# A change to a kernel

A Trainium2 kernel in raw Bass. Each change is traced through the code before it is run; then its result is given, and at the end why.

## The inputs

From the reference program:

~~~python
D_MODEL = 1024
BATCH = 1
SEQ = 256
DEPTH = 1
BLOCK = 128
EPS = 1e-6
MLA_HEADS = 8
MLA_NOPE = 64
MLA_ROPE = 32
MLA_V = 64
MLA_KV_RANK = 256
ROPE_THETA = 10000.0
DIL_PATTERNS = ((128, 1), (512, 4), (2048, 16))
N_DIL_GROUPS = 3
DIL_HEADS = 8
DIL_HEAD_DIM = 64
N_EXPERT_GROUPS = 4
EXPERTS_PER_GROUP = 8
N_EXPERTS = N_EXPERT_GROUPS * EXPERTS_PER_GROUP
TOP_K_EXPERT = 2
D_FF_EXPERT = 256
MLA_Q_COLS = MLA_HEADS * (MLA_NOPE + MLA_ROPE)
DIL_COLS = 3 * N_DIL_GROUPS * DIL_HEADS * DIL_HEAD_DIM
GATE_COLS = 2 * D_MODEL
IN_COLS = MLA_Q_COLS + MLA_KV_RANK + MLA_ROPE + DIL_COLS + GATE_COLS
DEPTH_2 = 2
HEAD_DIM = 128
MOBA_HEADS = 4
RET_HEADS = 4
MOBA_BLOCK = 256
MOBA_TOPK = 3
MOBA_QCHUNK = 32
RET_CHUNK = 128
CONV_WIDTH = 3
PEER_HEADS = 8
PEER_NKEYS = 128
PEER_NEXPERTS = PEER_NKEYS * PEER_NKEYS
PEER_TOPK = 16
PEER_DKEY = 256
PEER_TOKCHUNK = 128
N_EVEN = (DEPTH_2 + 1) // 2
N_ODD = DEPTH_2 // 2
MOBA_W = MOBA_HEADS * HEAD_DIM
RET_W = RET_HEADS * HEAD_DIM
def setup_inputs(seed=0):
    out = dict(first_inputs(seed))
    for name, value in second_inputs(seed + 1).items():
        if name != "x":
            out[name + "_2"] = value
    return out
def setup_inputs(seed=0):
    import zlib
    import numpy as np
    out = dict(_drawn_inputs(seed))
    spreads = {}
    factors = {'b_gate': 8.0,
     'q_norm_mla': 5.386,
     'k_norm_mla': 4.509,
     'q_norm_dil': 8.0,
     'b_router_group': 24.736,
     'b_router_expert': 3.621,
     'norm_ffn_2': 5.43,
     'final_norm_2': 8.004}
    for name, (base, spread) in spreads.items():
        noise = np.random.default_rng([zlib.crc32(name.encode()), seed]).standard_normal(out[name].shape)
        drawn = base * np.exp(spread * noise) if base else spread * noise
        out[name] = jnp.asarray(drawn.astype(out[name].dtype))
    for name, factor in factors.items():
        out[name] = (out[name] * factor).astype(out[name].dtype)
    return out
~~~

## The kernel

This version passes the check below. Parts that the changes do not touch are left out, as marked.

~~~python
from contextlib import ExitStack
import numpy as np
import concourse.bass as bass
from concourse import mybir
P = 128
F32 = mybir.dt.float32
I32 = mybir.dt.int32
U32 = mybir.dt.uint32
ALU = mybir.AluOpType
ACT = mybir.ActivationFunctionType
X = mybir.AxisListType.X
EPS = 1e-6
NEG = -1e30
T = 256
D = 1024
NSLOT = 6
# ... lines 17 to 19 left out
AR = 28672
H = 64
NX = 11
# ... lines 23 to 28 left out
        self.sem, self.n, self.now, self.plan = sem, 0, {}, None
    def up(self, *names, by=1):
        self.n += by
        for name in names:
            self.now[name] = self.n
        return by
    def mark(self, name):
        self.now[name] = self.n
    def at(self, name):
        return self.now.get(name, 1) if self.plan is None else self.plan[name]
    def restart(self):
        self.plan, self.now, self.n = self.now, {}, 0
class Table:
    def __init__(self, missing):
        self.missing, self.now, self.plan = missing, {}, None
# ... lines 44 to 50 left out
        self.plan, self.now = self.now, {}
# ... lines 52 to 62 left out
def build(nc, a, out):
    ctx = ExitStack()
    with ctx:
# ... lines 66 to 74 left out
        pe, ve, ac, po = signal("s_pe_done"), signal("s_dve_done"), signal("s_act_done"), signal("s_pool_done")
        landed = [signal(f"s_slot_landed{i}") for i in range(NSLOT + NX)]
        got = {}
        def fetched(name):
            if name not in got:
                got[name] = signal("s_got_" + name)
            return got[name]
        slot_of, spent = table(0), table((pe.sem, 1))
        emptied = table((ve.sem, 1))
        x = sb("x", [P, 2, D])
        xn = sb("xn", [P, 2, D])
        hT = sb("hT", [P, 8, T])
        ring = sb("ring", [P, NSLOT, 2048])
# ... lines 88 to 90 left out
        arena = sb("arena", [P, AR])
        vecs = sb("vecs", [P, 848])
        pos_i = sb("pos_i", [P, 2], I32)
        cm = sb("causal", [P, 384])[:, :]
        banks = ctx.enter_context(nc.psum_tensor("banks", [P, 8, 512], F32))
        smallp = [0]
        def sm(*shape):
            n = int(np.prod(shape))
            v = small[:, smallp[0]:smallp[0] + n]
            smallp[0] += n
            assert smallp[0] <= 2560
            if len(shape) == 2:
                v = v.rearrange("p (a b) -> p a b", a=shape[0])
            if len(shape) == 3:
                v = v.rearrange("p (a b c) -> p a b c", a=shape[0], b=shape[1])
            return v
# ... lines 107 to 110 left out
        class Rings:
# ... lines 112 to 116 left out
            def take(self, name, hold=False):
                while self.bank % 8 in self.held:
                    self.bank += 1
                b = self.bank % 8
                self.bank += 1
                if hold:
                    self.held.add(b)
                before, self.owner[b] = self.owner[b], name
                bank_of[name] = b
                return b, before
            def drop(self, name):
                self.held.discard(bank_of[name])
# ... lines 129 to 138 left out
        bank_of = table(0)
        rings = Rings()
# ... lines 141 to 147 left out
        Pj = arena[:, 0:2 * 7712].rearrange("p (c n) -> p c n", c=2)
        off = 2 * 7712
        qd = arena[:, off:off + 3072].rearrange("p (j t) -> p j t", t=T)
        kd = arena[:, off + 3072:off + 6144].rearrange("p (j t) -> p j t", t=T)
        off += 6144
        Bm = arena[:, off:off + 3 * 128 + 3 * 256]
# ... lines 154 to 171 stand in the diff
        qT = qd[0:96, 0:8, :]
        kT = kd[0:96, 0:8, :]
        nckv = vecs[:, 0:256]
        scratch = gain[:, 0, :]
        rb = sm(36)
        rw = sm(8, 36)
        iota32, ids, iota128, ones, tri, tri32 = sm(36), sm(4), sm(P), sm(P), sm(P), sm(32)
        i32 = iota32[:, 0:32]
        posf, ang, kk_, sn, cs = sm(2), sm(2, 16), sm(2, 16), sm(2, 16), sm(2, 16)
        ssq = sm(2, 24)
        ssc = sm(2)
# ... lines 183 to 188 stand in the diff
        tops, hid = sm(2, 128), sm(2, 128)
        top3 = tops.rearrange("p c (h k) -> p c h k", h=8)
        hid3 = hid.rearrange("p c (h k) -> p c h k", h=8)
        gz = sm(4)
        def past(e, mark, *of):
            for s in of:
                if s.at(mark):
                    e.wait_ge(s.sem, s.at(mark))
        def chain(e, s):
            if s.n:
                e.wait_ge(s.sem, s.n)
# ... lines 200 to 209 left out
        def used(name):
            spent[name] = (pe.sem, pe.n)
        def parts(n, kn):
            per = min(max(1, 2048 // n), 4 if n == 512 else 8)
            return [(k, min(per, kn - k)) for k in range(0, kn, per)]
        def load_tiles(e, name, w, c0, n, kn=8):
# ... lines 216 to 238 left out
        def take(name, hold=False):
            b, before = take_plain(name, hold)
            bank_before[name] = before
            return b, before
        rings.take = take
        def product(e, name, c0, n, lhs, kn=8):
            for k, m in parts(n, kn):
                product_part(e, name, c0, n, lhs, k, m, kn)
# ... lines 247 to 262 left out
        def turn(e, name, blocks):
            b, before = rings.take(name)
            if before is not None:
                e.wait_ge(*emptied[before])
            m = blocks[0].shape[1]
            for i, s in enumerate(blocks):
                r = e.transpose(banks[0:m, b, i * P:(i + 1) * P], s, ident[:, :])
            r.then_inc(pe.sem, pe.up(name))
        def act_unload(e, name, dst, src):
            e.wait_ge(pe.sem, pe.at(name))
            e.copy(dst, src).then_inc(ac.sem, ac.up(name))
            emptied[name] = (ac.sem, ac.n)
        def dve_unload(e, name, dst, src):
            e.wait_ge(pe.sem, pe.at(name))
            e.tensor_copy(dst, src).then_inc(ve.sem, ve.up(name))
            emptied[name] = (ve.sem, ve.n)
        def turned(name, m, n):
            return banks[0:m, bank_of[name], 0:n * P].rearrange("p (k c) -> p k c", k=n)
        def gain_fetch(e, n):
            g = fetched("gain_" + n)
            e.dma_start(gain[:, gain_of[n], :], row(gain_src[n], D)).then_inc(g.sem, g.up("all", by=16))
        def act_square(e, n, c):
            e.activation(xn[:, c, :], x[:, c, :], ACT.Square,
                         accum_out=ssn[n][:, c:c + 1]).then_inc(ac.sem, ac.up(("sq", n, c)))
        def dve_mean(e, s, m, name):
            e.tensor_scalar(s, s, 1.0 / m, EPS, ALU.mult, ALU.add).then_inc(ve.sem, ve.up(name))
# ... lines 289 to 294 left out
            e.wait_ge(ac.sem, ac.at(("sq", n, c)))
            dve_mean(e, ssn[n][:, c:c + 1], D, ("ms", n, c))
            dve_normed(e, n, c)
        def dve_normed(e, n, c):
            g = fetched("gain_" + n)
            e.wait_ge(g.sem, g.at("all"))
            e.wait_ge(po.sem, po.at(("ms", n, c)))
            e.scalar_tensor_tensor(xn[:, c, :], x[:, c, :], ssn[n][:, c:c + 1], gain[:, gain_of[n], :],
                                   ALU.mult, ALU.mult).then_inc(ve.sem, ve.up(("xn", n, c)))
        def pe_turn_chunk(e, n, c, src):
            for k in (0, 4):
                turn(e, ("hT", n, c, k), [src[:, (k + i) * P:(k + i + 1) * P] for i in range(4)])
# ... lines 307 to 310 left out
        def await_hT(e, n, c):
            e.wait_ge(ac.sem, ac.at(("hT", n, c, 0)))
            e.wait_ge(ve.sem, ve.at(("hT", n, c, 4)))
        def sp_residual(e, n, w):
# ... lines 315 to 321 stand in the diff
                if before is not None:
                    e.wait_ge(*emptied[before])
                for k in (0, 4):
                    s = slot_of[("res" + n, c0, k)]
                    wt = ring[:, s, :].rearrange("p (k c) -> p k c", k=4)
                    e.wait_ge(landed[s].sem, landed[s].at(("res" + n, c0, k)))
                    for i in range(4):
                        r = e.matmul(banks[:, b, :], lhs[:, k + i, c * P:(c + 1) * P], wt[:, i, :],
                                     start=(k + i == 0), stop=(k + i == 7))
                    r.then_inc(pe.sem, pe.up(name))
                    if c == 1:
# ... lines 333 to 339 stand in the diff
            a2 = half(1, 0)
            rings.drop(a2)
            e.wait_ge(ve.sem, ve.at(("xn", n, 0)))
            pe_turn_chunk(e, n, 0, xn[:, 0, :])
            mid0(e)
            a3 = half(1, 512)
            mid1(e)
            rings.drop(a3)
            e.wait_ge(ve.sem, ve.at(("xn", n, 1)))
            pe_turn_chunk(e, n, 1, xn[:, 1, :])
        def dve_residual(e, n, mid0, mid1):
            def add(c, c0):
                name = ("res" + n, c0, "c", c)
                v = x[:, c, c0:c0 + 512]
                e.wait_ge(pe.sem, pe.at(name))
                e.tensor_tensor(v, v, banks[:, bank_of[name], :], ALU.add).then_inc(ve.sem, ve.up(name))
                emptied[name] = (ve.sem, ve.n)
# ... lines 357 to 393 left out
        def blocks_of(job):
            return sum(p[2] for p in job["parts"]) // P
# ... lines 396 to 413 left out
                    e.wait_ge(ac.sem, ac.at((tag, "exp", n - 1)))
# ... lines 415 to 420 left out
                    e.wait_ge(ac.sem, ac.at((tag, "T", n - 2, 4 * ((m - 1) // 4))))
# ... lines 422 to 429 left out
        def dve_attend(e, tag, jobs, fills, fill, norm):
            E, _ = attend_at[tag]
# ... lines 432 to 436 left out
                        e.wait_ge(pe.sem, pe.at((tag, "E", n - 3)))
# ... lines 438 to 447 left out
                    e.tensor_scalar(mx[:, i, 1:2], mx[:, i, 0:1], -job["scale"], None,
                                    ALU.mult).then_inc(ve.sem, ve.up((tag, "mx", n)))
# ... lines 450 to 452 left out
        def act_attend(e, tag, jobs, fills, fill):
            E, PT = attend_at[tag]
            for n in range(len(jobs) + 2):
                if n < len(jobs):
                    job, i = jobs[n], n % 3
                    ev = E[:, i, 0:P * blocks_of(job)]
                    e.wait_ge(ve.sem, ve.at((tag, "mx", n)))
                    e.activation(ev, ev, ACT.Exp, bias=mx[:, i, 1:2], scale=job["scale"],
                                 accum_out=den[:, job["dcol"]:job["dcol"] + 1]).then_inc(ac.sem, ac.up((tag, "exp", n)))
                fill(e, fills(n))
                if 1 <= n <= len(jobs):
# ... lines 464 to 466 left out
                    for j in range(0, m, 4):
                        w_ = min(4, m - j)
# ... lines 469 to 471 left out
        def dve_normalise(e, tag, c, n, dst, h, dh):
            name = (tag, "o", c)
            e.wait_ge(ac.sem, ac.at((tag, "exp", n)))
            chain(e, ve)
            e.reciprocal(rden[:, 0:h], den[:, 8 * c:8 * c + h]).then_inc(ve.sem, ve.up())
            e.wait_ge(pe.sem, pe.at((tag, "v", n)))
            e.wait_ge(ve.sem, ve.n)
            e.tensor_tensor(dst.rearrange("p (h n) -> p h n", h=h),
# ... lines 480 to 489 stand in the diff
        FILL = [(1056 + 512 * j, half) for j in (0, 3, 6, 1, 4, 7, 2, 5, 8) for half in (0, 1)]
        FILL += [(5664 + 512 * j, half) for j in range(4) for half in (0, 1)]
        def filler(step):
            at = [0]
            def fill(e, n):
                for _ in range(n):
                    if at[0] < len(FILL):
                        step(e, *FILL[at[0]])
                        at[0] += 1
# ... lines 499 to 510 left out
        def dve_fill_step(e, c0, half):
            if half and c0 >= 5664:
                bt = tile(e, ("bias", c0), 0)[:, 0:512]
                for c in range(2):
                    name = ("in", c0, c)
                    e.wait_ge(pe.sem, pe.at(name))
                    e.tensor_tensor(Pj[:, c, c0:c0 + 512], banks[:, bank_of[name], 0:512], bt,
# ... lines 518 to 532 stand in the diff
                bo = 0 if c == 0 else 384
                dil_jobs.append(dict(
                    c=c, parts=[(qd[p0:p0 + 64, 4 * g + h // 2, c * P:(c + 1) * P],
# ... lines 536 to 554 stand in the diff
                e.dma_start(x[:, c, :], a["x"][0][c * P:(c + 1) * P, :]).then_inc(g.sem, g.up("all", by=16))
            g = fetched("ident")
            e.dma_start(ident[:, :], a["c_ident"]).then_inc(g.sem, g.up("all", by=16))
            fill = filler(sp_fill_step)
# ... lines 559 to 565 left out
                load_tiles(e, "o_mla", kview(a["w_o_mla"][0]), c0, 512, 4)
            for c0 in (0, 512):
                load_tiles(e, "o_dil", kview(a["w_o_dil"][0]), c0, 512, 4)
        def tensor_first(e):
            e.wait_ge(fetched("ident").sem, fetched("ident").at("all"))
            fill = filler(pe_fill_step)
            def turn_in(c):
                e.wait_ge(ve.sem, ve.at(("xn", "attn", c)))
# ... lines 574 to 593 left out
            for c in range(2):
                e.wait_ge(ve.sem, ve.at(("rope", "q", c)))
# ... lines 596 to 598 left out
            for c in range(2):
                e.wait_ge(ve.sem, ve.at(("rope", "k", c)))
                for hh in (0, 4):
# ... lines 602 to 632 stand in the diff
            e.wait_ge(ac.sem, ac.at(("hsq", tag)))
            e.tensor_reduce(ss, sq, X, ALU.add).then_inc(ve.sem, ve.up())
            e.wait_ge(ve.sem, ve.n)
            dve_mean(e, ss, n, ("hms", tag))
            e.wait_ge(po.sem, po.at(("hms", tag)))
            e.tensor_tensor(v, v, ss.unsqueeze(2).to_broadcast([P, h, n]), ALU.mult).then_inc(ve.sem, ve.up())
            e.wait_ge(ve.sem, ve.n)
            e.tensor_tensor(v, v, g, ALU.mult).then_inc(ve.sem, ve.up())
        def dve_rope(e, v, c_, s_, half, tmp, name):
            h = v.shape[1]
            a1, a2 = v[:, :, 0:half], v[:, :, half:2 * half]
# ... lines 644 to 680 left out
        def vector_first(e):
# ... lines 682 to 685 left out
            fill = filler(dve_fill_step)
# ... lines 687 to 703 left out
            e.wait_ge(fetched("kn_mla").sem, fetched("kn_mla").at("all"))
            e.wait_ge(ac.sem, ac.at(("ukv", 512, 1)))
            e.wait_ge(ac.sem, ac.at(("in", 1024, 0)))
            for c in range(2):
                e.tensor_copy(K[:, c, :, 0:64], kv4[:, c, :, 0:64]).then_inc(ve.sem, ve.up())
                e.tensor_copy(K[:, c, :, 64:96],
                              Pj[:, c, 1024:1056].unsqueeze(1).to_broadcast([P, 8, 32])).then_inc(ve.sem, ve.up(("K", c)))
                e.wait_ge(ve.sem, ve.n)
                dve_headnorm(e, ("k", c), K[:, c, :, :], ssq[:, c, 0:8],
                             vecs[:, 352:448].unsqueeze(1).to_broadcast([P, 8, 96]), 96)
# ... lines 714 to 757 stand in the diff
                    e.wait_ge(pe.sem, pe.at(name))
                    e.tensor_tensor(g, g, banks[:, bank_of[name], :], ALU.mult).then_inc(ve.sem, ve.up(name))
# ... lines 760 to 764 left out
        def scalar_first(e):
            gain_fetch(e, "attn")
            for c in range(2):
                e.wait_ge(fetched(f"x{c}").sem, fetched(f"x{c}").at("all"))
# ... lines 769 to 774 left out
                            row(a[src].rearrange("l g d -> (l g d)"), 192)).then_inc(g.sem, g.up("all", by=16))
            gain_fetch(e, "ffn")
            fill = filler(act_fill_step)
# ... lines 778 to 782 left out
            e.wait_ge(pe.sem, pe.at(("hT", "attn", 1, 4)))
            e.wait_ge(ac.sem, ac.at(("in", 512, 0)))
            e.wait_ge(ve.sem, ve.at(("in", 512, 1)))
            for c in range(2):
                e.activation(xn[:, c, 0:256], Pj[:, c, 768:1024], ACT.Square,
                             accum_out=ssc[:, c:c + 1]).then_inc(ac.sem, ac.up(("sqc", c)))
# ... lines 789 to 794 left out
            e.wait_ge(ve.sem, ve.at(("xn", "attn", 1)))
# ... lines 796 to 799 left out
                    e.wait_ge(ve.sem, ve.at(("rope", "q", 0)))
# ... lines 801 to 809 left out
            for c in range(2):
                for hh in (0, 4):
                    act_unload(e, ("qT", c, hh), qT[:, hh:hh + 4, c * P:(c + 1) * P], turned(("qT", c, hh), 96, 4))
            fill(e, 1)
            for c in range(2):
# ... lines 815 to 848 stand in the diff
            e.memset(mhalf, -0.5).then_inc(po.sem, po.up())
            e.wait_ge(po.sem, po.n)
            for c in range(2):
                pool_norm(e, "attn", c)
            e.wait_ge(fetched("x1").sem, fetched("x1").at("all"))
            def bring(name, dst, src):
                g = fetched(name)
                e.dma_start(dst, src).then_inc(g.sem, g.up("all", by=16))
# ... lines 857 to 886 left out
        at = [0]
# ... lines 888 to 909 left out
        both = place(5 * D)
# ... lines 911 to 916 left out
        more = place((NX - 2) * 2048).rearrange("p (i n) -> p i n", i=NX - 2)
# ... lines 918 to 973 left out
            def up(n):
                b, before = rings.take(("up", n), hold=True)
                e.wait_ge(ac.sem, ac.at(("gT", n, 0)))
                e.wait_ge(ve.sem, ve.at(("gT", n, 4)))
                if before is not None:
                    e.wait_ge(*emptied[before])
                for part in range(2):
                    wt = weights(n, part, 4)
                    for k in range(4):
                        for h in range(2):
                            r = e.matmul(banks[H * h:H * h + H, b, :], gT[:, n % 2, 4 * part + k, H * h:H * h + H],
                                         wt[h][:, k, :], start=(part == 0 and k == 0), stop=(part == 1 and k == 3))
                    r.then_inc(pe.sem, pe.up(("up", n)))
                    for h in range(2):
                        used(("x", n, h, part))
# ... lines 989 to 1020 left out
                    e.wait_ge(pe.sem, pe.at(("up", n - 2)))
                act_unload(e, ("gT", n, 0), gT[:, n % 2, 0:4, :], turned(("gT", n, 0), P, 4))
            def up(n):
                e.wait_ge(pe.sem, pe.at(("up", n)))
                if n - 2 >= lo:
                    e.wait_ge(pe.sem, pe.at(("heT", n - 2)))
                e.activation(he[:, n % 2, :], banks[:, bank_of[("up", n)], 0:256],
                             ACT.Silu).then_inc(ac.sem, ac.up(("silu", n)))
# ... lines 1029 to 1046 left out
                    e.wait_ge(pe.sem, pe.at(("up", n - 2)))
                dve_unload(e, ("gT", n, 4), gT[:, n % 2, 4:8, :], turned(("gT", n, 4), P, 4))
            def up(n):
                name = ("up", n)
                hv = he[:, n % 2, :]
                e.wait_ge(ac.sem, ac.at(("silu", n)))
                e.tensor_tensor(hv, hv, banks[:, bank_of[name], 256:512], ALU.mult).then_inc(ve.sem, ve.up(("he", n)))
                emptied[name] = (ve.sem, ve.n)
# ... lines 1055 to 1102 left out
        def sync_moe(e):
# ... lines 1104 to 1106 left out
            sp_tiles(e, 0, NTILE)
            over_branch(e, count_over(e), landed, lambda: sp_tiles(e, NTILE, NT))
# ... lines 1109 to 1115 stand in the diff
                    e.wait_ge(*emptied[before])
                await_hT(e, "ffn", c)
                for name in ("rbg", "rbe", "rwg", "rwe"):
                    e.wait_ge(fetched(name).sem, fetched(name).at("all"))
                for k in range(8):
# ... lines 1121 to 1127 stand in the diff
            def bank(name):
                b, before = rings.take(name)
                if before is not None:
# ... lines 1131 to 1133 left out
            e.wait_ge(fetched("tri").sem, fetched("tri").at("all"))
            e.wait_ge(po.sem, po.at("ones"))
# ... lines 1136 to 1162 left out
            def step(r, *names):
                r.then_inc(ve.sem, ve.up(*names))
# ... lines 1165 to 1290 left out
                e.wait_ge(ys_out[i].sem, ys_out[i].at("all"))
            for c in range(2):
                e.wait_ge(fetched(f"yb{c}").sem, fetched(f"yb{c}").at("all"))
# ... lines 1294 to 1301 left out
                e.wait_ge(ve.sem, ve.at(("xn", "ffn", c)))
                e.dma_start(h_rows[c * P:(c + 1) * P, :], xn[:, c, :]).then_inc(g.sem, g.up("all", by=16))
# ... lines 1304 to 1318 left out
                    e.wait_ge(ys_out[i].sem, ys_out[i].at("all"))
                g = fetched(f"yb{c}")
                e.dma_start(yb[:, c], y_view[:, c]).then_inc(g.sem, g.up("all", by=16))
            e.wait_ge(ve.sem, ve.at(("rope", "k", 1)))
            e.wait_ge(ve.sem, ve.at(("dred", 11)))
# ... lines 1324 to 1378 left out
                            e.wait_ge(fetched(f"yb{c}").sem, fetched(f"yb{c}").at("all"))
# ... lines 1380 to 1414 left out
            e.wait_ge(ve.sem, ve.at(("moba", "o", c) if k == 0 else ("cat", c)))
# ... lines 1416 to 1436 left out
                e.wait_ge(ve.sem, ve.at(("xn", "mix0", c)))
                pe_turn_chunk(e, "mix0", c, xn[:, c, :])
            turn_in(0)
            e.wait_ge(ac.sem, ac.at(("hT", "mix0", 0, 4)))
# ... lines 1441 to 1482 left out
            e.wait_ge(ve.sem, ve.at(("xn", "ffn20", 0)))
# ... lines 1484 to 1565 left out
            e.wait_ge(ac.sem, ac.at(("sq", "ffn20", 0)))
# ... lines 1567 to 1595 left out
                e.dma_start(dst, a[src]).then_inc(g.sem, g.up("all", by=16))
# ... lines 1597 to 1642 left out
        at[0] = 0
# ... lines 1644 to 1672 left out
        OB = (("cg", 0), ("hx", 0), ("cg", 1), ("hx", 1), ("bg", 0), ("bg", 1))
        OCOL = {"bg": 0, "cg": 1024, "hx": 2048}
# ... lines 1675 to 1755 left out
            e.wait_ge(g.sem, g.at("all"))
# ... lines 1757 to 1791 left out
                e.wait_ge(ve.sem, ve.at(("xn", n, c)))
# ... lines 1793 to 1811 left out
                e.wait_ge(ve.sem, ve.at(("O", c, 2 * hf + 1)))
# ... lines 1813 to 1815 left out
                e.wait_ge(ac.sem, ac.at(("O", c, 4 + hf)))
# ... lines 1817 to 1868 left out
                e.wait_ge(ve.sem, ve.at(("xn", what[2], 1)))
# ... lines 1870 to 1909 left out
                e.wait_ge(ac.sem, ac.at(("sq", n, c)))
# ... lines 1911 to 1926 left out
                e.wait_ge(ac.sem, ac.at(("O", c, j - 1)))
# ... lines 1928 to 1933 left out
                e.wait_ge(g.sem, g.at("all"))
# ... lines 1935 to 1960 left out
            def step(r, *names):
                r.then_inc(ve.sem, ve.up(*names))
# ... lines 1963 to 2152 left out
        def sync(e):
# ... lines 2154 to 2157 left out
            for c in range(2):
                e.wait_ge(ve.sem, ve.at(("xn", "fin", c)))
                g = fetched(f"out{c}")
                e.dma_start(out[0, c * P:(c + 1) * P, :], xn[:, c, :]).then_inc(g.sem, g.up("all", by=16))
            for c in range(2):
                g = fetched(f"out{c}")
# ... lines 2164 to 2170 stand in the diff
            pe_peer(e)
        def vector(e):
# ... lines 2173 to 2197 left out
        for part in (sync, tensor, vector, scalar, gpsimd):
# ... lines 2199 to 2215 left out
    for dil in (1, 4, 16):
# ... lines 2217 to 2238 left out
def kernel(**inputs):
# ... lines 2240 to 2246 left out
    gate, up, down = [np.asarray(data.pop(n))[0] for n in ("w_gate", "w_up", "w_down")]
# ... lines 2248 to 2256 left out
    for name, v in data.items():
        arrays[f"in_{name}_dram"] = v
        args[name] = nc.dram_tensor(f"in_{name}_dram", v.shape, mybir.dt.from_np(v.dtype),
# ... lines 2260 to 2265 left out
~~~

## The check

Each version is built for the chip and then run in the instruction-level simulator with its race detector on. The run must end, and the outputs must be finite and agree with the reference within bounds. A version can fail by a data race, a semaphore race, a deadlock, NaN or inf, wrong values, a read of memory that it has not written, or a refusal by the build. The simulator fills memory that was never written with NaN and refuses most reads of bytes that still belong to an earlier tile.

## Change 1, to the kernel above

~~~diff
--- before.py
+++ after.py
@@ -154,18 +154,21 @@
         off += 1152
         E = arena[:, off:off + 3 * 768].rearrange("p (i n) -> p i n", i=3)
         off += 2304
-        PT = arena[:, off:off + 2 * 768].rearrange("p (i n) -> p i n", i=2)
+        pt_at = off
         off += 1536
         kv_all = arena[:, off:off + 2048]
         kv = kv_all.rearrange("p (c n) -> p c n", c=2)
         kv4 = kv_all.rearrange("p (c h n) -> p c h n", c=2, h=8)
         assert off + 2048 <= AR
         moba_at = arena[:, AR - 1280:AR]
-        attend_at = {"mla": (E, PT), "dil": (E, PT),
-                     "moba": (moba_at[:, 0:768].rearrange("p (i n) -> p i n", i=3),
+        kv_at = off
+        PT_of = {"mla": [arena[:, pt_at + 256 * i:pt_at + 256 * (i + 1)] for i in range(4)],
+                 "dil": [arena[:, at_ + 768 * i:at_ + 768 * (i + 1)] for at_ in (pt_at, kv_at) for i in range(2)]}
+        RD_of = {"mla": arena[:, pt_at + 1024:pt_at + 1536], "dil": arena[:, kv_at + 1536:kv_at + 2048]}
+        attend_at = {"moba": (moba_at[:, 0:768].rearrange("p (i n) -> p i n", i=3),
                               moba_at[:, 768:1280].rearrange("p (i n) -> p i n", i=2))}
-        O = xn[:, 0, :].rearrange("p (c n) -> p c n", c=2)
-        OT = xn[:, 1, :].rearrange("p (k t) -> p k t", k=4)
+        OT_of = {"mla": xn[:, 0, :].rearrange("p (k t) -> p k t", k=4),
+                 "dil": xn[:, 1, :].rearrange("p (k t) -> p k t", k=4)}
         xflat = xn[:, :, :].rearrange("p c n -> p (c n)")
         K = xflat[:, 0:1536].rearrange("p (c h n) -> p c h n", c=2, h=8)
         ckT = xflat[:, 1536:2048].rearrange("p (k t) -> p k t", k=2)
@@ -183,6 +186,7 @@
         mx = sm(3, 2)
         den = sm(16)
         rden = sm(8)
+        rden64_of = {"mla": xn[:, 1, 0:512], "dil": scratch[:, 0:512]}
         ssd = sm(96)
         cw = sm(24)
         iota16 = sm(16)
@@ -315,7 +319,7 @@
             for c0 in (0, 512):
                 for k in (0, 4):
                     load(e, ("res" + n, c0, k), w[:, k:k + 4, c0:c0 + 512], 4)
-        def pe_residual(e, n, lhs, mid0, mid1, ready):
+        def pe_residual(e, n, lhs, second, mid0, mid1, ready):
             def half(c, c0):
                 name = ("res" + n, c0, "c", c)
                 b, before = rings.take(name, hold=True)
@@ -333,7 +337,9 @@
                         used(("res" + n, c0, k))
                 return name
             ready(e, 0)
-            a0, a1 = half(0, 0), half(0, 512)
+            a0 = half(0, 0)
+            second(e)
+            a1 = half(0, 512)
             rings.drop(a0)
             rings.drop(a1)
             ready(e, 1)
@@ -480,10 +486,142 @@
                             banks[:, bank_of[name], 0:h * dh].rearrange("p (h n) -> p h n", h=h),
                             rden[:, 0:h].unsqueeze(2).to_broadcast([P, h, dh]), ALU.mult).then_inc(ve.sem, ve.up(name))
             emptied[name] = (ve.sem, ve.n)
+        def score_plan(one, other):
+            w_ = one["parts"][0][2]
+            return [(h, h, g, g * w_) if (g + 1) * w_ <= 512 else (2, h, g, h * w_)
+                    for g in range(len(one["parts"])) for h in range(2)]
+        def pe_pairs(e, tag, jobs, among):
+            PT = PT_of[tag]
+            n_ = len(jobs) // 2
+            def scores(i):
+                plan = score_plan(jobs[2 * i], jobs[2 * i + 1])
+                last = {b: at_ for at_, (b, _, _, _) in enumerate(plan)}
+                seen = set()
+                for at_, (b, h, g, col) in enumerate(plan):
+                    name, part = (tag, "s", i, b), jobs[2 * i + h]["parts"][g]
+                    if b not in seen:
+                        seen.add(b)
+                        _, before = rings.take(name)
+                        if before is not None:
+                            e.wait_ge(*emptied[before])
+                    r = e.matmul(banks[:, bank_of[name], col:col + part[2]], part[0], part[1], start=True, stop=True)
+                    if last[b] == at_:
+                        r.then_inc(pe.sem, pe.up(name))
+            def turns(n):
+                m = blocks_of(jobs[n])
+                e.wait_ge(ac.sem, ac.at((tag, "exp", n)))
+                for j in range(0, m, 4):
+                    turn(e, (tag, "T", n, j), [E[:, n % 3, (j + r) * P:(j + r + 1) * P] for r in range(min(4, m - j))])
+                pe.mark((tag, "E", n))
+            def turn_sums(c):
+                e.wait_ge(ve.sem, ve.at((tag, "rden", c)))
+                turn(e, (tag, "rd", c), [rden64_of[tag][:, P * k:P * (k + 1)] for k in range(4)])
+            def values(i):
+                c, k, m = jobs[2 * i]["c"], i % 4, blocks_of(jobs[2 * i])
+                name = (tag, "o", c)
+                if k == 0:
+                    _, before = rings.take(name, hold=True)
+                    if before is not None:
+                        e.wait_ge(*emptied[before])
+                e.wait_ge(ac.sem, ac.at((tag, "T", 2 * i + 1, 4 * ((m - 1) // 4))))
+                for j in range(m):
+                    for h in range(2):
+                        r = e.matmul(banks[H * h:H * h + H, bank_of[name], P * k:P * (k + 1)], jobs[2 * i + h]["vs"][j],
+                                     PT[(2 * i + h) % 4][:, P * j:P * (j + 1)], start=(j == 0), stop=(j == m - 1))
+                r.then_inc(pe.sem, pe.up((tag, "v", i)))
+                if k == 3:
+                    rings.drop(name)
+            for i in range(n_ + 2):
+                if i < n_:
+                    scores(i)
+                among(e, i)
+                if 1 <= i <= n_:
+                    turns(2 * i - 2)
+                    turns(2 * i - 1)
+                if i in (5, 9):
+                    turn_sums(i // 4 - 1)
+                if i >= 2:
+                    values(i - 2)
+        def dve_pairs(e, tag, jobs, among):
+            n_ = len(jobs) // 2
+            def softmax(n):
+                job, i = jobs[n], n % 3
+                if n >= 3:
+                    e.wait_ge(pe.sem, pe.at((tag, "E", n - 3)))
+                at_ = 0
+                for b, h, g, col in score_plan(jobs[n - n % 2], jobs[n - n % 2 + 1]):
+                    if h == n % 2:
+                        name, part = (tag, "s", n // 2, b), job["parts"][g]
+                        e.wait_ge(pe.sem, pe.at(name))
+                        e.scalar_tensor_tensor(E[:, i, at_:at_ + part[2]], part[3], part[4],
+                                               banks[:, bank_of[name], col:col + part[2]],
+                                               ALU.mult, ALU.add).then_inc(ve.sem, ve.up())
+                        emptied[name] = (ve.sem, ve.n)
+                        at_ += part[2]
+                e.wait_ge(ve.sem, ve.n)
+                e.tensor_reduce(mx[:, i, 0:1], E[:, i, 0:at_], X, ALU.max).then_inc(ve.sem, ve.up())
+                e.wait_ge(ve.sem, ve.n)
+                e.tensor_scalar(mx[:, i, 1:2], mx[:, i, 0:1], -job["scale"], None,
+                                ALU.mult).then_inc(ve.sem, ve.up((tag, "mx", n)))
+            def inverse(c):
+                if c:
+                    e.wait_ge(pe.sem, pe.at((tag, "rd", 0)))
+                e.wait_ge(ac.sem, ac.at((tag, "exp", 8 * c + 7)))
+                chain(e, ve)
+                e.reciprocal(rden, den[:, 8 * c:8 * c + 8]).then_inc(ve.sem, ve.up())
+                e.wait_ge(ve.sem, ve.n)
+                e.tensor_copy(rden64_of[tag].rearrange("p (h n) -> p h n", h=8),
+                              rden.unsqueeze(2).to_broadcast([P, 8, H])).then_inc(ve.sem, ve.up((tag, "rden", c)))
+            def normalise(c):
+                name = (tag, "o", c)
+                e.wait_ge(ac.sem, ac.at((tag, "rd", c)))
+                e.wait_ge(pe.sem, pe.at((tag, "v", 4 * c + 3)))
+                e.tensor_tensor(OT_of[tag][:, :, c * P:(c + 1) * P],
+                                banks[:, bank_of[name], :].rearrange("p (k t) -> p k t", k=4),
+                                RD_of[tag].rearrange("p (k t) -> p k t", k=4),
+                                ALU.mult).then_inc(ve.sem, ve.up((tag, "OT", c)))
+                emptied[name] = (ve.sem, ve.n)
+            for i in range(n_ + 2):
+                if i < n_:
+                    softmax(2 * i)
+                    softmax(2 * i + 1)
+                if i in (4, 8):
+                    inverse(i // 4 - 1)
+                among(e, i)
+                if i in (5, 9):
+                    normalise(i // 4 - 1)
+        def act_pairs(e, tag, jobs, among):
+            PT = PT_of[tag]
+            n_ = len(jobs) // 2
+            def exps(n):
+                job, i = jobs[n], n % 3
+                ev = E[:, i, 0:P * blocks_of(job)]
+                e.wait_ge(ve.sem, ve.at((tag, "mx", n)))
+                e.activation(ev, ev, ACT.Exp, bias=mx[:, i, 1:2], scale=job["scale"],
+                             accum_out=den[:, job["dcol"]:job["dcol"] + 1]).then_inc(ac.sem, ac.up((tag, "exp", n)))
+            def turned_in(n):
+                m = blocks_of(jobs[n])
+                if n >= 4:
+                    e.wait_ge(pe.sem, pe.at((tag, "v", n // 2 - 2)))
+                for j in range(0, m, 4):
+                    w_ = min(4, m - j)
+                    act_unload(e, (tag, "T", n, j), PT[n % 4][:, P * j:P * (j + w_)].rearrange("p (k c) -> p k c", k=w_),
+                               turned((tag, "T", n, j), P, w_))
+            for i in range(n_ + 2):
+                if i < n_:
+                    exps(2 * i)
+                    exps(2 * i + 1)
+                among(e, i)
+                if 1 <= i <= n_:
+                    turned_in(2 * i - 2)
+                    turned_in(2 * i - 1)
+                if i in (5, 9):
+                    c = i // 4 - 1
+                    if c:
+                        e.wait_ge(ve.sem, ve.at((tag, "OT", 0)))
+                    act_unload(e, (tag, "rd", c), RD_of[tag].rearrange("p (k t) -> p k t", k=4), turned((tag, "rd", c), P, 4))
         def causal_part(c, lhsT, rhs_of):
             return (lhsT, rhs_of(0, (c + 1) * P), (c + 1) * P, cm[:, 0:P] if c == 0 else cm[:, P:384], 1.0)
-        def none_of(n):
-            return 0
         w_in, w_ukv = kview(a["w_in"][0]), a["w_ukv"][0].rearrange("(k p) n -> p k n", p=P)
         b_gate = a["b_gate"].rearrange("l g d -> (l g d)")
         FIRST = ((512, 512), (1024, 32), (0, 512))
@@ -518,15 +656,14 @@
                                     ALU.add).then_inc(ve.sem, ve.up(name))
                     emptied[name] = (ve.sem, ve.n)
                 spent[("bias", c0)] = (ve.sem, ve.n)
-        def mla_fills(n):
-            return 1 if n < 10 or n in (11, 13, 15) else 0
+        MLA_FILL = (2, 1, 1, 1, 1, 1, 1, 1, 1, 1)
+        DIL_FILL = (1, 1, 1, 0, 1, 1, 1, 0, 0, 0)
         mla_jobs, dil_jobs = [], []
         for c in range(2):
             for h in range(8):
                 mla_jobs.append(dict(
                     c=c, parts=[causal_part(c, qT[:, h, c * P:(c + 1) * P], lambda lo, hi, h=h: kT[:, h, lo:hi])],
-                    scale=96 ** -0.5, vs=[kv4[:, kc, h, 64:128] for kc in range(c + 1)], oc=64 * h, dh=64,
-                    dcol=8 * c + h))
+                    scale=96 ** -0.5, vs=[kv4[:, kc, h, 64:128] for kc in range(c + 1)], dcol=8 * c + h))
                 p0 = 64 * (h % 2)
                 slope = 2.0 ** (-8.0 * (h + 1.0) / 8)
                 kw = (c + 1) * P
@@ -536,19 +673,10 @@
                                  kd[p0:p0 + 64, 4 * g + h // 2, 0:kw], kw,
                                  Bm[:, bo + g * kw:bo + (g + 1) * kw], -8.0 * slope) for g in range(3)],
                     scale=0.125, vs=[Pj[:, kc, 4128 + 512 * g + 64 * h:4128 + 512 * g + 64 * h + 64]
-                                     for g in range(3) for kc in range(c + 1)], oc=64 * h, dh=64, dcol=8 * c + h))
+                                     for g in range(3) for kc in range(c + 1)], dcol=8 * c + h))
         DIL = [(g, c, w, go) for g in range(3) for c in range(2) for w, go in ((0, 448), (1, 640))]
         def dil_cols(g, w):
             return 1056 + 1536 * w + 512 * g
-        def m0_fills(n):
-            return 1 if n in (3, 5) else 0
-        def merge_steps(step):
-            at = [0]
-            def fill(e, n):
-                for _ in range(n):
-                    step(e, (0, 512)[at[0]])
-                    at[0] += 1
-            return fill
         def sync_first(e):
             for c in range(2):
                 g = fetched(f"x{c}")
@@ -602,31 +730,42 @@
                     turn(e, ("kT", c, hh), [K[:, c, h, :] for h in range(hh, hh + 4)])
                 fill(e, 1)
             e.wait_ge(ac.sem, ac.at(("kT", 1, 4)))
-            pe_attend(e, "mla", mla_jobs, mla_fills, fill)
-            for c in range(2):
-                e.wait_ge(ve.sem, ve.at(("mla", "o", c)))
-                turn(e, ("OTm", c), [O[:, c, k * P:(k + 1) * P] for k in range(4)])
-            fill(e, 4)
-            for g, c, w, _ in DIL:
-                lo = dil_cols(g, w)
-                e.wait_ge(ve.sem, ve.at(("dn", g, c, w)))
-                turn(e, ("dT", g, c, w), [Pj[:, c, lo + P * i:lo + P * (i + 1)] for i in range(4)])
-                if w:
-                    fill(e, 1)
+            pe_pairs(e, "mla", mla_jobs, lambda e, i: fill(e, MLA_FILL[i]))
+            def turn_heads(g):
+                for g_, c, w, _ in DIL:
+                    if g_ == g:
+                        lo = dil_cols(g, w)
+                        e.wait_ge(ve.sem, ve.at(("dn", g, c, w)))
+                        turn(e, ("dT", g, c, w), [Pj[:, c, lo + P * i:lo + P * (i + 1)] for i in range(4)])
+            turn_heads(0)
+            turn_heads(1)
+            fill(e, 2)
+            turn_heads(2)
             e.wait_ge(ac.sem, ac.at(("dT", 2, 1, 1)))
-            def m0(e, c0):
-                product(e, "o_mla", c0, 512, OT, 4)
-            pe_attend(e, "dil", dil_jobs, m0_fills, merge_steps(m0))
-            for c in range(2):
-                e.wait_ge(ve.sem, ve.at(("dil", "o", c)))
-                turn(e, ("OTd", c), [O[:, c, k * P:(k + 1) * P] for k in range(4)])
-            e.wait_ge(ac.sem, ac.at(("OTd", 0)))
-            e.wait_ge(ve.sem, ve.at(("OTd", 1)))
-            for c0 in (0, 512):
-                product(e, "o_dil", c0, 512, OT, 4)
-            e.wait_ge(ve.sem, ve.at(("m", 512, 1)))
-            for c in range(2):
-                pe_turn_chunk(e, "m", c, Pj[:, c, 5664:6688])
+            def among(e, i):
+                fill(e, DIL_FILL[i])
+                if i in (8, 9):
+                    c0 = 512 * (i - 8)
+                    e.wait_ge(ve.sem, ve.at(("mla", "OT", 1)))
+                    product(e, "o_mla", c0, 512, OT_of["mla"], 4)
+            pe_pairs(e, "dil", dil_jobs, among)
+            for c in range(2):
+                e.wait_ge(ve.sem, ve.at(("dil", "OT", c)))
+                for c0 in (0, 512):
+                    name, s = ("o_dil", c0, c), slot_of[("o_dil", c0, 0)]
+                    _, before = rings.take(name)
+                    if before is not None:
+                        e.wait_ge(*emptied[before])
+                    e.wait_ge(landed[s].sem, landed[s].at(("o_dil", c0, 0)))
+                    wt = ring[:, s, :].rearrange("p (k c) -> p k c", k=4)
+                    for k in range(4):
+                        r = e.matmul(banks[:, bank_of[name], :], OT_of["dil"][:, k, c * P:(c + 1) * P], wt[:, k, :],
+                                     start=(k == 0), stop=(k == 3))
+                    r.then_inc(pe.sem, pe.up(name))
+                    if c:
+                        used(("o_dil", c0, 0))
+            e.wait_ge(ve.sem, ve.at(("m", 512, 0)))
+            pe_turn_chunk(e, "m", 0, Pj[:, 0, 5664:6688])
         def dve_headnorm(e, tag, v, ss, g, n):
             h = v.shape[1]
             sq = scratch[:, 0:h * n].rearrange("p (h n) -> p h n", h=h)
@@ -714,44 +853,51 @@
                 dve_rope(e, K[:, c, :, 64:96], cs[:, c, :], sn[:, c, :], 16, scratch, ("rope", "k", c))
             fill(e, 5)
             e.wait_ge(fetched("causal").sem, fetched("causal").at("all"))
-            def norm_mla(e, c, n):
-                dve_normalise(e, "mla", c, n, O[:, c, :], 8, 64)
-            dve_attend(e, "mla", mla_jobs, mla_fills, fill, norm_mla)
-            for i, (g, c, w, _) in enumerate(DIL):
-                sq = scratch[:, 512 * (i % 2):512 * (i % 2) + 512].rearrange("p (h n) -> p h n", h=8)
-                e.wait_ge(ac.sem, ac.at(("dsq", i)))
-                e.tensor_reduce(ssd[:, 8 * i:8 * i + 8], sq, X, ALU.add).then_inc(ve.sem, ve.up(("dred", i)))
-                if i % 4 == 3:
+            def sums(g):
+                for i in range(4 * g, 4 * g + 4):
+                    sq = scratch[:, 512 * (i % 2):512 * (i % 2) + 512].rearrange("p (h n) -> p h n", h=8)
+                    e.wait_ge(ac.sem, ac.at(("dsq", i)))
+                    e.tensor_reduce(ssd[:, 8 * i:8 * i + 8], sq, X, ALU.add).then_inc(ve.sem, ve.up(("dred", i)))
+                e.wait_ge(ve.sem, ve.n)
+                dve_mean(e, ssd[:, 32 * g:32 * g + 32], 64, ("dms", g))
+            def scale_heads(items):
+                e.wait_ge(fetched("qn_dil").sem, fetched("qn_dil").at("all"))
+                e.wait_ge(fetched("kn_dil").sem, fetched("kn_dil").at("all"))
+                for i in items:
+                    g, c, w, go = DIL[i]
+                    lo = dil_cols(g, w)
+                    v = Pj[:, c, lo:lo + 512].rearrange("p (h n) -> p h n", h=8)
+                    r = ssd[:, 8 * i:8 * i + 8].unsqueeze(2).to_broadcast([P, 8, 64])
+                    gv = vecs[:, go + 64 * g:go + 64 * g + 64].unsqueeze(1).to_broadcast([P, 8, 64])
+                    e.wait_ge(po.sem, po.at(("dms", g)))
+                    e.tensor_tensor(v, v, r, ALU.mult).then_inc(ve.sem, ve.up())
                     e.wait_ge(ve.sem, ve.n)
-                    dve_mean(e, ssd[:, 32 * g:32 * g + 32], 64, ("dms", g))
-            e.wait_ge(fetched("qn_dil").sem, fetched("qn_dil").at("all"))
-            e.wait_ge(fetched("kn_dil").sem, fetched("kn_dil").at("all"))
-            for i, (g, c, w, go) in enumerate(DIL):
-                lo = dil_cols(g, w)
-                v = Pj[:, c, lo:lo + 512].rearrange("p (h n) -> p h n", h=8)
-                r = ssd[:, 8 * i:8 * i + 8].unsqueeze(2).to_broadcast([P, 8, 64])
-                gv = vecs[:, go + 64 * g:go + 64 * g + 64].unsqueeze(1).to_broadcast([P, 8, 64])
-                e.wait_ge(po.sem, po.at(("dms", g)))
-                e.tensor_tensor(v, v, r, ALU.mult).then_inc(ve.sem, ve.up())
-                e.wait_ge(ve.sem, ve.n)
-                e.tensor_tensor(v, v, gv, ALU.mult).then_inc(ve.sem, ve.up(("dn", g, c, w)))
-            fill(e, 10)
+                    e.tensor_tensor(v, v, gv, ALU.mult).then_inc(ve.sem, ve.up(("dn", g, c, w)))
+            def among_mla(e, i):
+                fill(e, MLA_FILL[i])
+                if i in (0, 4, 8):
+                    sums(i // 4)
+                if i in (2, 3, 6, 7):
+                    lo = 4 * (i // 4) + 2 * (i % 2)
+                    scale_heads((lo, lo + 1))
+            dve_pairs(e, "mla", mla_jobs, among_mla)
+            scale_heads(range(8, 12))
+            fill(e, 2)
             e.wait_ge(fetched("band").sem, fetched("band").at("all"))
-            def m0(e, c0):
-                for c in range(2):
-                    name = ("o_mla", c0, c)
-                    g = Pj[:, c, 5664 + c0:5664 + c0 + 512]
-                    e.wait_ge(ac.sem, ac.at(("sig", c)))
-                    e.wait_ge(pe.sem, pe.at(name))
-                    e.tensor_tensor(g, g, banks[:, bank_of[name], :], ALU.mult).then_inc(ve.sem, ve.up(name))
-                    emptied[name] = (ve.sem, ve.n)
-            def norm_dil(e, c, n):
-                e.wait_ge(ac.sem, ac.at(("OTm", c)))
-                dve_normalise(e, "dil", c, n, O[:, c, :], 8, 64)
-            dve_attend(e, "dil", dil_jobs, m0_fills, merge_steps(m0), norm_dil)
-            dve_unload(e, ("OTd", 1), OT[:, :, P:2 * P], turned(("OTd", 1), P, 4))
-            for c0 in (0, 512):
-                for c in range(2):
+            def among_dil(e, i):
+                fill(e, DIL_FILL[i])
+                if i in (8, 9):
+                    for c in range(2):
+                        c0 = 512 * (i - 8)
+                        name = ("o_mla", c0, c)
+                        g = Pj[:, c, 5664 + c0:5664 + c0 + 512]
+                        e.wait_ge(ac.sem, ac.at(("sig", c)))
+                        e.wait_ge(pe.sem, pe.at(name))
+                        e.tensor_tensor(g, g, banks[:, bank_of[name], :], ALU.mult).then_inc(ve.sem, ve.up(name))
+                        emptied[name] = (ve.sem, ve.n)
+            dve_pairs(e, "dil", dil_jobs, among_dil)
+            for c in range(2):
+                for c0 in (0, 512):
                     name = ("o_dil", c0, c)
                     g = Pj[:, c, 6688 + c0:6688 + c0 + 512]
                     m = Pj[:, c, 5664 + c0:5664 + c0 + 512]
@@ -815,34 +961,34 @@
                 for hh in (0, 4):
                     act_unload(e, ("kT", c, hh), kT[:, hh:hh + 4, c * P:(c + 1) * P], turned(("kT", c, hh), 96, 4))
                 fill(e, 1)
-            act_attend(e, "mla", mla_jobs, mla_fills, fill)
-            for i, (g, c, w, _) in enumerate(DIL):
-                lo = dil_cols(g, w)
-                sq = scratch[:, 512 * (i % 2):512 * (i % 2) + 512].rearrange("p (h n) -> p h n", h=8)
-                e.wait_ge(ac.sem, ac.at(("in", lo, c)))
-                if i >= 2:
-                    e.wait_ge(ve.sem, ve.at(("dred", i - 2)))
-                else:
-                    e.wait_ge(ve.sem, ve.at(("rope", "k", 1)))
-                e.activation(sq, Pj[:, c, lo:lo + 512].rearrange("p (h n) -> p h n", h=8),
-                             ACT.Square).then_inc(ac.sem, ac.up(("dsq", i)))
-            for c in range(2):
-                act_unload(e, ("OTm", c), OT[:, :, c * P:(c + 1) * P], turned(("OTm", c), P, 4))
-            fill(e, 4)
+            def among_mla(e, i):
+                fill(e, MLA_FILL[i])
+                if i in (0, 4, 8):
+                    for i_ in range(i, i + 4):
+                        g, c, w, _ = DIL[i_]
+                        lo = dil_cols(g, w)
+                        sq = scratch[:, 512 * (i_ % 2):512 * (i_ % 2) + 512].rearrange("p (h n) -> p h n", h=8)
+                        e.wait_ge(ac.sem, ac.at(("in", lo, c)))
+                        if i_ >= 2:
+                            e.wait_ge(ve.sem, ve.at(("dred", i_ - 2)))
+                        else:
+                            e.wait_ge(ve.sem, ve.at(("rope", "k", 1)))
+                        e.activation(sq, Pj[:, c, lo:lo + 512].rearrange("p (h n) -> p h n", h=8),
+                                     ACT.Square).then_inc(ac.sem, ac.up(("dsq", i_)))
+            act_pairs(e, "mla", mla_jobs, among_mla)
             for g, c, w, _ in DIL:
+                if (g, c, w) == (2, 0, 0):
+                    fill(e, 2)
                 act_unload(e, ("dT", g, c, w), (qd, kd)[w][:, 4 * g:4 * g + 4, c * P:(c + 1) * P],
                            turned(("dT", g, c, w), P, 4))
-                if w:
-                    fill(e, 1)
-            def m0(e, c0):
-                if c0 == 0:
+            def among_dil(e, i):
+                fill(e, DIL_FILL[i])
+                if i == 8:
                     e.wait_ge(ve.sem, ve.at(("in", 7200, 1)))
                     for c in range(2):
                         v = Pj[:, c, 5664:7712]
                         e.activation(v, v, ACT.Sigmoid).then_inc(ac.sem, ac.up(("sig", c)))
-            e.wait_ge(ve.sem, ve.at(("mla", "o", 1)))
-            act_attend(e, "dil", dil_jobs, m0_fills, merge_steps(m0))
-            act_unload(e, ("OTd", 0), OT[:, :, 0:P], turned(("OTd", 0), P, 4))
+            act_pairs(e, "dil", dil_jobs, among_dil)
             for c in range(2):
                 act_turned_chunk(e, "m", c)
         def gpsimd_first(e):
@@ -1109,7 +1255,11 @@
             rings.narrow(NSLOT)
         def tensor_moe(e):
             def ready(e, c):
-                await_hT(e, "m", 1)
+                await_hT(e, "m", c)
+            def second(e):
+                e.wait_ge(ve.sem, ve.at(("m", 512, 1)))
+                pe_turn_chunk(e, "m", 1, Pj[:, 1, 5664:6688])
+                pe.mark("first")
             def router(e, c):
                 b, before = rings.take(("lg", c), hold=True)
                 if before is not None:
@@ -1121,7 +1271,7 @@
                     r = e.matmul(banks[:, b, 0:36], hT[:, k, c * P:(c + 1) * P], rw[:, k, :],
                                  start=(k == 0), stop=(k == 7))
                 r.then_inc(pe.sem, pe.up(("lg", c)))
-            pe_residual(e, "ffn", hT, nothing, lambda e: router(e, 0), ready)
+            pe_residual(e, "ffn", hT, second, nothing, lambda e: router(e, 0), ready)
             router(e, 1)
             rings.drop(("lg", 0))
             rings.drop(("lg", 1))
@@ -2164,7 +2314,6 @@
                 e.wait_ge(g.sem, g.at("all"))
         def tensor(e):
             tensor_first(e)
-            pe.mark("first")
             tensor_moe(e)
             pe.mark("moe")
             tensor_even(e)
~~~

### Trace

1. Inventory, in diff order.
 - Arena: `PT` becomes four tiles per tag. `RD_of` is added, `O` is dropped, and `OT_of` sits in `xn[:,0]` (mla) and `xn[:,1]` (dil).
 - `rden64_of` uses `xn[:,1,0:512]` and `scratch[:,0:512]`.
 - `pe_residual` gains `second`.
 - `score_plan`, `pe_pairs`, `dve_pairs` and `act_pairs` are new. `none_of`, `mla_fills`, `m0_fills` and `merge_steps` go.
 - Fill counts become `MLA_FILL` and `DIL_FILL`. Jobs lose `oc` and `dh`.
 - The tensor, vector and scalar first phases are reordered, and `o_dil` runs chunk by chunk.
 - `ready` awaits only chunk c, and `pe.mark("first")` moves into `second`.

2. Arena columns: Pj ends at 15424, qd at 18496, kd at 21568, Bm at 22720 and E at 25024 = `pt_at`. `kv_at` is 26560 and kv ends at 28608.
 - The mla PT tiles fill 25024-26048, and RD fills 26048-26560.
 - The dil PT tiles start at 25024, 25792, 26560 and 27328 (ending at 28096), and RD runs 28096-28608. AR is 28672, so all of it fits.

3. Do the dil tiles overwrite live kv or mla RD? The first dil `turned_in` follows ACT's wait on `(dil, "mx", 1)`. DVE produces that after `normalise(1)` of mla, which waited on `(mla, "v", 7)` and on the RD unload. PE's last kv read and DVE's last RD read are therefore done.

4. `xn`: K is xflat 0-1536 and ckT is 1536-2048.
 - `rden64` of mla (1024-1536) is first written at DVE step 4, behind PE score waits that lie after every kT turn.
 - OT of mla is written later still. OT of dil (1024-2048) follows mla's last `rd` turn. `o_mla` reads only `xn[:,0]`, which dil does not write.
 - `scratch` for dil: the squares are all reduced (`dred` 11) before any dil `inverse`. The later fetch that waits on `("dred", 11)` stands after the `yb` loads and their `ys_out` waits, so it comes far after dil.

5. Values and normalisation. `values(i)` writes head h to partitions 64h..64h+63, columns 128k. `first_mm` clears bank × quadrant, and the two heads lie in different quadrants, so their interleaved groups do not clear each other. The groups of earlier k are finished.
 - Turning `rden64` block k puts head 2k on partitions 0-63 and head 2k+1 on 64-127, which matches. Each DVE multiply has one PSUM input.

6. Buffer reuse.
 - `softmax(n)` waits on E n-3. That turn waited on exp n-3, so `mx` is safe too.
 - `turned_in(n)` for n>=4 waits on `v` n//2-2, the last reader of PT[n%4].
 - RD for c=1 waits on `("OT", 0)`. The second `rden64` waits on `("rd", 0)`, and DVE's own writes are chained.

7. Fill counts: `MLA_FILL` sums to 11, the middle gives 2 and `DIL_FILL` gives 6, so 19 of 26. Seven must come before; some of those lines are left out. With seven, non-gate columns finish at mla step 9. The g=1 and g=2 squares at steps 4 and 8 need FILL indices up to 9 and 15, reached at steps 1 and 7.

8. Can bank rotation deadlock? The danger is a turn of job 2i-2 needing a bank that DVE or ACT empties only after `softmax(2i+1)`, which itself waits on E(2i-2). Take half 0 as holding two banks (`product_part` is not printed), the last such pair as banks 0 and 1, and the pointer at 2.
 - mla step 2: scores 2,3; fill 4,5; turns 6,7; o in 0.
 - Step 3: scores 1,2; turns 3,4. Job 4 takes 3; job 5 takes fill bank 4, whose release needs only E4.
 - Step 5: scores 4,5; turns 6,7; `rd` in 1. Step 6: scores 2,3; fill 4,5; turns 6,7; o in 0, after `normalise(0)`.
 - Steps 8 and 9 have no scores. No cycle.

9. Same count in dil.
 - Step 4: scores 6,0,1; fill drops 3,4; job 6 takes 2, job 7 takes 3.
 - Step 5: scores 4,5,6; fill 0,1; job 8 takes 2,3; job 9 takes 4,5, needing at most E8; `rd` takes 6.
 - Step 6: scores 7,2,3; job 10 takes 4,5; job 11 takes 6,7; o takes 0, released after `softmax(13)`, which needs E10.
 - Step 8: `o_mla` takes 1,2. DVE waits on `sig`, and ACT issues that before its own turns are due. It all advances.

10. `score_plan`: mla (w 128 or 256, one part) gives two banks. dil c=0 gives columns 0, 128 and 256 in banks h. dil c=1 (w=256): g=0 and g=1 fit in banks h; g=2 gives `(2, h, 2, 256*h)`, so both heads share the third bank, filling 512 columns. Each is a single matmul, and a second `start=True` clears bits, not data. DVE reads after the bank's last increment, recorded at `last[b]`. Values are right.

11. Row tiles in that shared bank: dil operands start at `p0 = 64 * (h % 2)`, so head 0 uses rows 0-63 and head 1 rows 64-127. The two matmuls are back to back with no wait. The Trainium skill's page PSUM — Partial Sum Buffer says writes from different row tiles to one bank × quadrant at once collide on silicon. Byte ranges are disjoint and TensorE matmuls complete in program order, so no byte-level race arises. Whether the simulator's bank check covers two TensorE instructions is not shown. This stays open as the main risk.

12. Tail. `await_hT(e, "m", 0)` needs DVE's chunk 0 unload. That may sit behind DVE's c=1 merge, which needs `o_dil` c=1, already issued. `second` waits on `("m", 512, 1)` and then turns chunk 1; `half(1, ...)` follows `ready(e, 1)`. The `first` mark still covers the last Pj turn. Its waiters are not printed; a residual load behind it would lock, but no printed line shows one.

13. Removed names: no printed line still uses `none_of`, `O`, `OT` or `attend_at["mla"]`. The moba entry remains.

14. Forecast: memory reuse, counts and bank order close. The riskiest new access is the shared third score bank. Its columns are disjoint, and `last[b]` places the increment after both heads' writes. The row-tile collision is possible rather than certain under this check, so a pass is the likelier outcome.

Verdict before the run: it passes the check (chance of passing: 66 in 100).

### Result

The version failed with a data race.

~~~text
PsumBankConflict: PSUM bank conflict (core 0): PE WRITE(banks) and the earlier PE WRITE(banks) both use PSUM bank 7, partitions 0-31, and nothing orders them: the earlier instruction is PE instruction #471 and engine PE is only synchronized with PE instructions through #457. PSUM collision: two Tensor Engine matmuls from different row tiles (stationary operands at SBUF partitions 0 and 64, tiling mode 64x128) write the same PSUM bank quadrant (partitions 0-127 and 0-127) without ordering. The PE array runs different row tiles of one tiling mode concurrently; on trn2 this is NRT error 1004 (PSUM_COLLISION) at 4 or more fp32 columns per matmul and silently wrong sums at 1-2 columns.
Prior Instruction I-1416 :  PE Matmult wait:S[s_dve_done]>=203 out=[dt.float32@banks_set+3584:[[4096, 128], [1, 256]]] in=[dt.float32@arena_set+20544:[[28672, 64], [1, 256]], dt.float32@arena_set+17600:[[28672, 64], [1, 128]]] start_tensor_calc=True stop_tensor_calc=True tile_size=(64, 128) tile_position=(0, 0) 
Current Instruction I-1417 :  PE Matmult out=[dt.float32@banks_set+3840:[[4096, 128], [1, 256]]] in=[dt.float32@arena_set+1855552:[[28672, 64], [1, 256]], dt.float32@arena_set+1852608:[[28672, 64], [1, 128]]] start_tensor_calc=True stop_tensor_calc=True tile_size=(64, 128) tile_position=(64, 0)  update:S[s_pe_done]++1
~~~

## Trying a fix

Step 11 found this: `(2, h, 2, 256*h)` makes I-1416 (tile_position (0, 0)) and I-1417 ((64, 0)) write bank 7 at +3584 and +3840 with no wait between. One repair is for I-1416 to signal completion and PE to wait for it; a fourth bank would disturb the rotation.

~~~diff
--- before.py
+++ after.py
@@ -508,4 +508,7 @@
                     if last[b] == at_:
                         r.then_inc(pe.sem, pe.up(name))
+                    elif b == 2:
+                        r.then_inc(pe.sem, pe.up())
+                        e.wait_ge(pe.sem, pe.n)
             def turns(n):
                 m = blocks_of(jobs[n])
~~~

The first matmul into the shared bank now increments `s_pe_done` on completion, and the second follows a wait for that exact count. Banks 0 and 1 of each pair keep one row tile each. The wait is met by PE's own earlier work, so it adds no cycle, and bank counts stay as they were. All later counts follow `pe.n`. The remaining risk is a hidden fault in the dil tail, the residual order or the moved `first` mark. Chance of passing: 77 in 100.

The patched version passed the check.

The run confirms that ordering the two g=2 matmuls is enough for the check; the patched version was not run on a chip. It cures the fault and keeps the shared third bank, giving up the overlap of those two matmuls in each `dil` pair of chunk 1. "a fourth bank would disturb the rotation" is not shown as a fault: it would shift later banks. No other printed place needs mending.

## Why change 1 failed

The deciding rule is in the message and in the Trainium skill's PSUM page: different row tiles may not write one bank × quadrant at the same time, and disjoint columns do not help. Before the change no printed line paired two heads' scores in one bank, and the parts of one job share `p0`; the old scores in `pe_attend` are left out, so likely one row tile wrote each score bank. A chip would be harmed too: each matmul writes 256 fp32 columns, above the four at which error 1004 was measured.

The trace in hindsight. Step 11 had the right pair and cited the right rule, then kept it open: "Byte ranges are disjoint and TensorE matmuls complete in program order, so no byte-level race arises". That sentence speaks only of bytes and does not bear on the collision, which the cited page reports for two TensorE writes from different row tiles of one tiling mode into one bank × quadrant. `p0`, the `(2, h, g, h * w_)` tuple and the missing wait in `scores` were enough to find the collision, given that rule; that the simulator reports it was shown only by the run.

Step 10's "Values are right" weighed the cleared bits, the columns and the order of DVE's read, not how the two matmuls run together.

Step 14 said that "`last[b]` places the increment after both heads' writes". That orders DVE's read, not one PE write against the other. Its conclusion that "a pass is the likelier outcome" was wrong: nothing printed ordered the two writes.

Step 9's bank numbers rested on an assumed starting pointer. They put the third score bank of pair 4 at bank 1, while the message shows bank 7, so its absolute numbers are not the real ones. The patched version takes the same banks in the same order, and its run ended without a deadlock.

To carry over. When matmuls use different row tiles, as these with K of 64 at start partitions 0 and 64 do, check that no two row tiles write one PSUM bank × quadrant with nothing that orders them; disjoint columns and in-order completion do not protect them.
